# A change to a kernel

A Trainium2 kernel in Tile. Each change is traced through the code before it is run; then its result is given, and at the end why.

## The inputs

From the reference program:

~~~python
D_MODEL = 1024
BATCH = 1
SEQ = 2048
DEPTH = 1
D_MIX = 2 * D_MODEL
A_HEADS = 16
A_HEAD_DIM = 64
A_WIDTH = A_HEADS * A_HEAD_DIM
A_ROT_DIM = A_HEAD_DIM // 4
DILATED_PATTERNS = ((128, 1), (512, 4), (2048, 16))
MLA_HEADS = 8
MLA_Q_RANK = 256
MLA_KV_RANK = 128
MLA_NOPE_DIM = 64
MLA_ROPE_DIM = 32
MLA_V_DIM = 64
MLA_WIDTH = MLA_HEADS * MLA_V_DIM
N_MEM = 256
MEM_HEADS = 4
MEM_HEAD_DIM = 128
MEM_WIDTH = MEM_HEADS * MEM_HEAD_DIM
ROPE_THETA = 500000.0
Q_BLOCK = 128
NORM_EPS = 1e-5
NEG_INF = -1e30
DEEPNORM_ALPHA = (2 * DEPTH) ** 0.25
DEEPNORM_BETA = (8 * DEPTH) ** -0.25
IN_SPLITS = (A_WIDTH, A_WIDTH, A_WIDTH, A_WIDTH,
             MLA_Q_RANK, MLA_KV_RANK, MLA_ROPE_DIM, MLA_WIDTH,
             MEM_WIDTH, MEM_WIDTH)
D_IN = sum(IN_SPLITS)
kernel_name = "hymba_dilated_mla_memory_deepnorm"
_first_inputs = setup_inputs
_narrow_inputs = setup_inputs
~~~

The reference program's inputs, by name, type and shape:

~~~text
x: float32 [1, 2048, 1024]
mem: float32 [1, 256, 1024]
positions: int32 [1, 2048]
g_emb: float32 [1024]
b_emb: float32 [1024]
w_in: float32 [1, 1024, 6048]
g_cq: float32 [1, 256]
g_ckv: float32 [1, 128]
w_uq: float32 [1, 256, 768]
w_ukv: float32 [1, 128, 1024]
w_mem_kv: float32 [1, 1024, 1024]
g_out_a: float32 [1, 1024]
g_out_b: float32 [1, 512]
g_out_m: float32 [1, 512]
w_out: float32 [1, 2048, 1024]
g_post: float32 [1, 1024]
b_post: float32 [1, 1024]
~~~

## The kernel

This version passes the check below. Parts that the changes do not touch are left out, as marked.

~~~python
import math
from collections import deque
from contextlib import ExitStack
import concourse.bass as bass
import concourse.tile as tile
from concourse import mybir
from concourse.masks import make_identity
from concourse._compat import with_exitstack
F32 = mybir.dt.float32
F32R = mybir.dt.float32r
F16 = mybir.dt.float16
BF16 = mybir.dt.bfloat16
# ... lines 13 to 18 left out
S, D, P = 2048, 1024, 128
NT, NCH, NQ = S // P, D // P, S // 512
AH, AE = 16, 64
BH = 8
MH = 4
# ... lines 24 to 29 left out
B_QA, B_KA, B_G, B_V, B_MQ, B_C = 0, 8, 16, 32, 40, 44
# ... lines 31 to 37 left out
def two_pi_parts():
    import numpy as np
    parts, rest = [], 2.0 * math.pi
    for bits in (8, 8, 8):
# ... lines 42 to 44 left out
        parts.append(v)
        rest -= v
    parts.append(float(np.float32(rest)))
    return parts
@with_exitstack
def tile_layer(ctx: ExitStack, tc: tile.TileContext, x, mem, pos, invf, sgn, g_embT, b_embT, g_emb, b_emb, w_in,
               g_cqT, g_ckvT, w_uq, w_ukv, w_mkv, g_outT, w_out, g_post, b_post, out):
    nc = tc.nc
    dram = ctx.enter_context(tc.tile_pool(name="dram", bufs=1, space=DRAM))
    cpool = ctx.enter_context(tc.tile_pool(name="const", bufs=1))
    banks = {}
    def psum(stack, **kinds):
        for kind, (bufs, width) in kinds.items():
            pool = stack.enter_context(tc.tile_pool(name="ps_" + kind, bufs=bufs, space=PSUM, reuse_waits="tile"))
            banks[kind] = (pool, width)
    def bank(kind, dt=F32):
        pool, width = banks[kind]
        return pool.tile([P, (512 if dt == F32 else 1024) * width], dt, tag=kind, name="ps_" + kind)
    def ps_mm():
        return bank("mm")
    def ps_x(dt=F32):
        return bank("x", dt)
    def ps_o():
        return bank("o")
    def in_order(*more):
        return tc.manual_schedule(engines={mybir.EngineType.PE, *more})
    EALL = mybir.EngineType.SP, mybir.EngineType.Activation, mybir.EngineType.DVE, mybir.EngineType.Pool
    def scratch(name, shape, dt=F32):
        return dram.tile(shape, dt, name=name)
    qh_n = scratch("qh_n", [AH, AE, S], F16)
    q_r = scratch("q_r", [AH, 2 * AE, S], F16)
    k_n = scratch("k_n", [AH, 2 * AE, S + WRAP], F16)
    kh_r = scratch("kh_r", [AH, AE, S], F16)
    mraw = scratch("mraw", [AH, 48, P])
    mneg = scratch("mneg", [AH * 8, 256], F16)
    ascale_d = scratch("ascale_d", [P, AH])
    va_d = scratch("va_d", [AH // 2, S + WRAP, 258], F16)
# ... lines 82 to 97 left out
    vb_d = scratch("vb_d", [BH // 2, S, 258], F16)
    un_b = scratch("un_b", [1, BH * 64], BF16)
    ob_d = scratch("ob_d", [S, BH * 64])
    om_d = scratch("om_d", [S, MH * P])
    h_d = scratch("h_d", [S, D])
    mkv_d = scratch("mkv_d", [2 * MH, P, 2, 256])
# ... lines 104 to 107 left out
    ident_h = cpool.tile([P, P], F16, name="ident_h")
# ... lines 109 to 115 left out
    def rsqrt(pool, dst, var, tag, bufs=2, meanwhile=None):
# ... lines 117 to 119 left out
        if meanwhile is not None:
# ... lines 121 to 141 left out
    def mm3(ps, chunks, between=None):
        n = 3 * len(chunks)
        i = 0
        for sh, sl, mh, ml in chunks:
            if between is not None:
# ... lines 147 to 151 left out
    def step():
        if fill:
            f = fill.popleft()
            if f is not None:
# ... lines 156 to 176 left out
    def split_weights(pool, src, n, tag="w", raws=1, raw=None):
        if raw is None:
            raw = pool.tile([P, n], F32, tag=tag + "r", bufs=raws, name="w_raw")
        if src is not None:
            nc.sync.dma_start(out=raw, in_=src)
        wh = pool.tile([P, n], F32, tag=tag + "h", name="w_h")
        nc.scalar.copy(R(wh[:]), raw)
        wl = pool.tile([P, n], F32, tag=tag + "l", name="w_l")
        nc.gpsimd.tensor_tensor(out=R(wl[:]), in0=raw, in1=wh, op=ALU.subtract)
        return wh, wl
    def value_block(vpool, chunks, vnat, unscale, dst, w, vt_bufs=1, both=False):
        amax = vpool.tile([P, NQ], F32, tag="vmx", name="v_amax")
        vt = vpool.tile([P, S], F32, tag="vt", bufs=vt_bufs, name="v_t")
        for n in range(NQ):
            ps = chunks(n)
            nc.scalar.activation(vt[:, n * 512:(n + 1) * 512], ps, AF.Copy, scale=w.un)
# ... lines 193 to 202 left out
        vh = vpool.tile([P, S], F16, tag="vh", bufs=1, name="v_h")
        vl = vpool.tile([P, S], F16, tag="vl", bufs=1, name="v_l")
# ... lines 205 to 209 left out
        def turn(half, src, o):
            def go():
                pt = ps_x(F16)
# ... lines 213 to 218 left out
                else:
                    nc.scalar.copy(vo, pv)
                if half == 1 and o and dst is not None:
                    dst_t = dst.rearrange("(t p) c -> p t c", p=P)
                    nc.sync.dma_start(out=dst_t[:, 0:NT], in_=vnat[:].rearrange("p t h c -> p t (h c)"))
                    nc.sync.dma_start(out=dst_t[:, NT:], in_=vnat[:, 0:WRAP // P].rearrange("p t h c -> p t (h c)"))
            return go
        return [turn(half, src, o) for half in range(2) for src, o in ((vh, 0), (vl, 65))]
    early = ExitStack()
# ... lines 228 to 234 stand in the diff
        hc = [st.enter_context(tc.tile_pool(name=f"hT{n}", bufs=1)).tile([P, 2, NCH, 512], F16, name=f"hT{n}") for n, st in enumerate(hpools)]
        hh, hl = [t[:, 0] for t in hc], [t[:, 1] for t in hc]
        def row(pool, src, n, name, dt=F32):
            t = pool.tile([P, n], dt, bufs=1, name=name)
            nc.sync.dma_start(out=t, in_=AP(src, 0, [[0, P], [1, n]]))
# ... lines 240 to 243 left out
        def root_power(dst, src):
            y = wpool.tile([P, 1], F32, tag="rp", name="rp")
            nc.vector.tensor_scalar(out=y.bitcast(I32), in0=src.bitcast(I32), scalar1=-0.5, scalar2=float(0x5F3759DF + (14 << 23)),
                                    op0=ALU.mult, op1=ALU.add)
            nc.vector.tensor_scalar(out=dst.bitcast(I32), in0=y.bitcast(I32), scalar1=0x7F800000, scalar2=None, op0=ALU.bitwise_and)
        class Block:
            def __init__(self, b, aside=False):
                self.b, self.aside = b, aside
# ... lines 252 to 266 stand in the diff
                nc.tensor.matmul(ps[:, 8:9], ones_f, self.fro, start=True, stop=True, skip_group_check=True)
                self.ws = wpool.tile([P, 1], F32, tag="ws", name="ws")
# ... lines 269 to 275 stand in the diff
                nc.scalar.activation(self.wh, self.raw, AF.Copy, scale=self.ws)
            def low(self):
                if not self.aside:
                    nc.vector.scalar_tensor_tensor(out=self.wl, in0=self.raw, scalar=self.ws, in1=self.wh, op0=ALU.mult, op1=ALU.subtract)
                    return
                nc.scalar.activation(self.raw, self.raw, AF.Copy, scale=self.ws)
                nc.gpsimd.tensor_tensor(out=self.wl, in0=self.raw, in1=self.wh, op=ALU.subtract)
            def split(self):
                if self.fro is None:
                    self.square()
                if self.un is None:
                    self.scale()
                self.high()
                self.low()
                return self
            def parts(self, c):
                f = slice(c * P, (c + 1) * P)
                return self.wh[:, f], self.wl[:, f]
# ... lines 294 to 297 left out
        def meanwhile(n, *blocks):
            for f in (Block.load, Block.square, Block.split)[n:n + 1]:
# ... lines 300 to 308 left out
        def token_bound(gT, bT):
            t = nz.tile([P, 4], F32, bufs=1, name="tb")
            row1 = nz.tile([1, P + 1], F32, bufs=1, name="tb_row")
            one = nz.tile([P, P], F32, bufs=1, name="tb_one")
            nc.vector.memset(one, 1.0)
            j = nz.tile([P, NCH], F32, bufs=1, name="tb_j")
            nc.vector.tensor_reduce(out=t[:, 0:1], in_=gT, axis=AX.X, op=ALU.max, apply_absolute_value=True)
            nc.scalar.activation(j, bT, AF.Square, accum_out=t[:, 1:2])
# ... lines 317 to 321 left out
            nc.tensor.matmul(ps2[:, 1:2], one, t[:, 1:2], start=True, stop=True, skip_group_check=True)
            nc.scalar.activation(t[:, 2:3], ps2[:, 0:1], AF.Square)
            nc.vector.scalar_tensor_tensor(out=t[:, 3:4], in0=t[:, 2:3], scalar=float(D), in1=ps2[:, 1:2], op0=ALU.mult, op1=ALU.add)
            nc.vector.tensor_scalar(out=hbound, in0=t[:, 3:4], scalar1=2.0, scalar2=None, op0=ALU.mult)
            root_power(hs[:, 0:1], hbound[:])
# ... lines 327 to 338 stand in the diff
            for c in range(NCH):
                nc.tensor.matmul(ps[:, 0:1], sq[:, c * P:(c + 1) * P], ones_b, start=(c == 0), stop=(c == NCH - 1))
            if block is not None:
                block.scale(ps)
            t = nz.tile([P, 1], F32, tag="wsum", bufs=2, name="w_sum")
            nc.vector.tensor_copy(t, ps[:, 0:1])
            return t
# ... lines 346 to 349 left out
        def norm_of(raw, norm, block=None):
            head_sums(column_sums(squares(raw, block), block), norm)
        def power_of(i, a, b):
            n, p = norms[:, i, a:b], powers[:, i, a:b]
            if a == 0:
                t = nz.tile([P, 1], F32, tag="wpair", bufs=2, name="w_pair")
# ... lines 356 to 364 left out
        def query_scales():
            power_of(1, 0, 8)
            t = nz.tile([P, 8], F32, bufs=1, name="qs_t")
            m = nz.tile([P, 2], F32, bufs=1, name="qs_m")
# ... lines 369 to 372 left out
            pick = nz.tile([P, AH], F32, bufs=1, name="pick")
# ... lines 374 to 377 left out
            mb = nz.tile([P, P], F32, bufs=1, name="qs_mb")
# ... lines 379 to 381 left out
            af = nz.tile([P, AH], F32, bufs=1, name="qs_af")
            nc.vector.tensor_scalar(out=af, in0=ps[:, 0:AH], scalar1=AE ** -0.5 * 2.0 ** -24, scalar2=None, op0=ALU.mult)
            nc.sync.dma_start(out=ascale_d, in_=af)
        def to_r(t):
            return t.rearrange("p (j r) -> p r j", r=16)
# ... lines 387 to 392 stand in the diff
                if un is not None:
                    self.fold(un)
            def fold(self, un):
                scale = sk.tile([P, 1], F32, tag="st_sc", bufs=4, name="st_sc")
                nc.vector.tensor_tensor(out=scale, in0=self.scale, in1=un, op=ALU.mult)
                self.scale = scale[:]
            def rows(self, d, half=0):
                r0 = 64 * half + 8 * self.d8
                return d[:, r0:r0 + 8, :]
            def take(self, src, n):
                c = slice(n * 512, (n + 1) * 512)
                hi = sk.tile([P, 512], F16, tag="st_h", name="st_h")
                nc.scalar.activation(hi, src, AF.Copy, scale=self.scale)
                nc.sync.dma_start(out=self.rows(qh_n if self.is_q else k_n)[:, :, c], in_=hi)
# ... lines 407 to 415 stand in the diff
                else:
                    nc.vector.scalar_tensor_tensor(out=lo, in0=src, scalar=self.scale, in1=hi, op0=ALU.mult, op1=ALU.subtract)
                    nc.sync.dma_start(out=self.rows(k_n, 1)[:, :, c], in_=lo)
                    if n == 0:
                        nc.sync.dma_start(out=self.rows(k_n)[:, :, S:S + WRAP], in_=hi[:, 0:WRAP])
                        nc.sync.dma_start(out=self.rows(k_n, 1)[:, :, S:S + WRAP], in_=lo[:, 0:WRAP])
                if n == NQ - 1:
                    nc.sync.dma_start(out=self.rows(q_r, 1) if self.is_q else self.rows(kh_r), in_=self.hr)
                    if self.is_q:
                        nc.sync.dma_start(out=self.rows(q_r), in_=self.lr)
        def tables():
            with tc.tile_pool(name="tg", bufs=1, reuse_waits="tile", side="right") as p0:
# ... lines 428 to 457 left out
        def query_norms(*blocks):
            for d8 in blocks:
                raw = sk.tile([P, D], F32, tag="wq", bufs=1, name="w_raw")
                nc.sync.dma_start(out=raw, in_=w_in[B_QA + d8])
                norm_of(raw, norms[:, 1, d8:d8 + 1])
        def plain(is_q, blocks):
            for d8 in blocks:
                w = Block((B_QA if is_q else B_KA) + d8).load()
                if not is_q:
                    norm_of(w.raw, norms[:, 0, d8:d8 + 1], w)
# ... lines 468 to 474 stand in the diff
        def rotary(is_q):
            base = B_QA if is_q else B_KA
            wa, wb = (Block(base + i).load() for i in range(2))
            for i, w in enumerate((wa, wb)):
                if not is_q:
# ... lines 480 to 483 left out
            sa, sb = Sink(is_q, 0), Sink(is_q, 1)
            for n in range(NQ):
                tb = []
                for which in range(2):
                    t = ro.tile([P, 512], F32, tag=f"trg{which}", name="trg")
                    nc.sync.dma_start(out=t, in_=AP(trig_d[which], n * 512, [[0, 16], [S, 8], [1, 512]]))
                    tb.append(t)
# ... lines 491 to 493 left out
                if is_q and n == 1:
                    values0.append(Block(B_V).split())
                for first, u1, other, u2, op, sink in ((pa, wa.un, pb, wb.un, ALU.subtract, sa), (pb, wb.un, pa, wa.un, ALU.add, sb)):
# ... lines 497 to 503 left out
        def embed(p0):
            gT, bT = (p0.tile([P, NCH], F32, name=z) for z in ("gT", "bT"))
            xs, mvs, pts, two, sums, csum = {}, {}, {}, [], {}, {}
            def load(t):
                xs[t] = p0.tile([P, D], F32, tag="xt", bufs=6, name="xt")
                nc.sync.dma_start(out=xs[t], in_=x[t * P:(t + 1) * P, :])
            def spread(t):
                if t % 2 == 0:
                    mvs[t // 2] = p0.tile([P, 2, 2], F32, tag="mv", bufs=2, name="mv")
                layer_stats(p0, xs[t], mvs[t // 2][:, t % 2, :])
            def roots(t, n, meanwhile=None):
                ts, mv = slice(t, t + n), mvs[t // 2][:, t % 2:t % 2 + n, :]
                nc.vector.tensor_copy(stats[:, 0, ts], mv[:, :, 0])
                rsqrt(p0, stats[:, 1, ts], mv[:, :, 1], "rs", 2, meanwhile)
# ... lines 518 to 529 left out
            def split(i):
                g, n, half, c = place(i)
                hf, pt = p0.tile([P, 2, 256], F32, tag="hf", bufs=2, name="hf"), pts.pop(i)
                for k in range(2):
                    nc.scalar.activation(hf[:, k, :], pt[:, 256 * k:256 * k + 256], AF.Identity, bias=bT[:, c + k:c + k + 1],
                                         scale=gT[:, c + k:c + k + 1])
                nc.scalar.copy(hh[n][:, c:c + 2, half], hf)
                nc.gpsimd.tensor_tensor(out=hl[n][:, c:c + 2, half], in0=hf, in1=hh[n][:, c:c + 2, half], op=ALU.subtract)
# ... lines 538 to 544 stand in the diff
                        nc.tensor.matmul(sums[b][:, half], w, h[n][:, k, half], start=(i % 8 == 0 and k == 0 and j == 0),
                                         stop=(i % 8 == 7 and k == c + 1 and j == 2), skip_group_check=True)
                if i % 8 == 7:
                    sinks[b].take(sums[b][:], n)
            for t, src in ((gT, g_embT), (bT, b_embT)):
                nc.sync.dma_start(out=t, in_=src)
            load(0)
            load(1)
            two.append(Block(B_KA + 2).load())
# ... lines 554 to 570 stand in the diff
                g, k = i // 4 + 1, i % 4
                if g < 8:
                    if k == 0:
                        spread(2 * g)
                    if k == 1:
                        spread(2 * g + 1)
                if i < 32:
                    split(i)
                if g < 8:
                    if k == 1:
                        roots(2 * g, 2)
                    if k == 2:
                        normalise(2 * g)
# ... lines 584 to 604 stand in the diff
            powers = nz.tile([P, 2, 8], F32, bufs=1, name="powers")
            kscale = nz.tile([P, 8], F32, bufs=1, name="kscale")
            qscale = nz.tile([P, 8], F32, bufs=1, name="qscale")
            hbound = nz.tile([P, 1], F32, bufs=1, name="hbound")
            ones_b = nz.tile([P, 1], BF16, bufs=1, name="ones_b")
            same_head = nz.tile([P, P], F32, bufs=1, name="same_head")
            with tc.tile_pool(name="p0", bufs=1, side="right") as p0, in_order(*EALL):
# ... lines 612 to 618 stand in the diff
                with tc.tile_pool(name="sl", bufs=2, reuse_waits="tile", side="right") as sl:
                    plain(True, range(2, 8))
                    rotary(True)
        def gate_chunk(g, w, n, between):
            ps = project(w, n, between)
            sg = gz.tile([P, 512], F32, tag="sg", name="sg")
            nc.scalar.activation(sg, ps, AF.Silu, scale=w.un)
            (nc.gpsimd if 0 < g < 10 else nc.vector).tensor_scalar(out=sg, in0=sg, scalar1=gO[:, g:g + 1], scalar2=None, op0=ALU.mult)
            nc.sync.dma_start(out=gate_d[g * P:(g + 1) * P, n * 512:(n + 1) * 512], in_=sg)
        def gate_block(g, between, w, *after):
            after = [Block(b, g < 10) for b in after]
# ... lines 630 to 633 left out
        with tc.tile_pool(name="va", bufs=2, reuse_waits="tile", side="right") as va, in_order(*EALL):
            ws = [*values0, Block(B_V + 1).load(), *(Block(B_V + b) for b in range(2, 8)), *(Block(B_G + g) for g in range(2))]
            va.tile([P, S], F32, tag="vt", bufs=1, name="v_t")
            vn = [va.tile([P, NT, 2, 129], F16, bufs=1, name=f"va_n{i}") for i in range(2)]
            tiles, rows = {}, []
            scales = va.tile([P, 8], F32, bufs=1, name="v_sc")
            def begin():
                for t in vn:
                    nc.vector.memset(t[:, :, :, 64:65], 1.0)
                rows.extend((row(va, g_emb, D, "ge"), row(va, b_emb, D, "be")))
                for t in range(3):
                    load(t)
            def load(t):
                if t < NT:
                    tiles[t] = va.tile([P, D], F32, tag="hn", bufs=3, name="hn")
                    nc.sync.dma_start(out=tiles[t], in_=x[t * P:(t + 1) * P, :])
# ... lines 650 to 655 left out
            def store(t):
                nc.sync.dma_start(out=h_d[t * P:(t + 1) * P, :], in_=tiles.pop(t))
                load(t + 3)
# ... lines 659 to 667 left out
            def values(b, w, n):
                if n == 0:
                    ws[b + 2].load()
# ... lines 671 to 693 left out
        with tc.tile_pool(name="gm", bufs=2, reuse_waits="tile", side="right") as gm, in_order():
# ... lines 695 to 707 left out
            kz = [gm.tile([P, 2, S], F16, bufs=1, name=f"d1k{i}") for i in range(2)]
# ... lines 709 to 711 left out
            def load_pair(pair):
                qt, kt = gm.tile([P, S], F16, tag="d1q", name="d1q"), kz[pair % 2]
# ... lines 714 to 718 left out
            def maxima(pair):
                q, kt = got.pop()
                if pair + 1 < AH // 2:
                    got.append(load_pair(pair + 1))
# ... lines 723 to 725 left out
                for t in range(16):
                    a, b = max(0, 8 * t - 4), min(128, 8 * t + 12)
                    z = a - (8 * t - 4)
                    jobs.append((q[:, t * P:(t + 1) * P], kr[:, :, :, a:b], wm1[:, :, z:z + b - a]))
                for c in range(4):
                    for t in range(4):
# ... lines 732 to 734 left out
                        jobs.append((q[:, st:st + 509:4], kr[:, :, c:c + 13:4, a:b], wm2[:, :, z:z + b - a]))
                for r in range(16):
                    jobs.append((q[:, r:r + 2033:16], kr[:, :, r:r + 1, :], wm3))
                for i in (16 * p + t for t in range(16) for p in range(3)):
# ... lines 739 to 742 left out
                    for e in range(2):
                        junk = gm.tile([P, 256], BF16, tag="d1j", name="d1j")
                        nc.vector.tensor_tensor_reduce(out=junk[:, 0:n].rearrange("p (a b) -> p a b", a=rhs.shape[2]), in0=o[:, e], in1=mask,
                                                       scale=1.0, scalar=NEG, op0=ALU.add, op1=ALU.max,
                                                       accum_out=mc[:, 48 * e + i:48 * e + i + 1])
# ... lines 748 to 751 left out
                nc.scalar.copy(mr, pt[0:96, 0:P])
# ... lines 753 to 763 left out
        p1.enter_context(in_order())
        def memory_kv(p0):
# ... lines 766 to 768 left out
            for i in range(2):
                t = p0.tile([P, D], F32, tag="mwr", name="memr")
                nc.sync.dma_start(out=t, in_=mem[i * P:(i + 1) * P, :])
                mt.append(t)
            def turn_mem(c):
# ... lines 774 to 778 left out
                nc.scalar.copy(R(memh[:, c:c + 2, :]), pv)
                nc.vector.tensor_tensor(out=R(meml[:, c:c + 2, :]), in0=pv, in1=memh[:, c:c + 2, :], op=ALU.subtract)
            def finish(b, ps):
                t = p0.tile([P, 2, 256], F32, tag="mkv", bufs=2, name="mkv")
                if b < MH:
                    nc.scalar.copy(R(t[:, 0, :]), ps[:, 0:256])
# ... lines 785 to 788 left out
                nc.scalar.copy(vt, ps[:, 0:256])
                def turn():
# ... lines 791 to 793 left out
                    pv = pt[:, 0:256].rearrange("p (k e) -> p k e", k=2)
                    nc.scalar.copy(R(t[:, :, 0:P]), pv)
                    nc.vector.tensor_tensor(out=R(t[:, :, P:2 * P]), in0=pv, in1=t[:, :, 0:P], op=ALU.subtract)
                    nc.sync.dma_start(out=mkv_d[b], in_=t)
                fill.insert(2, turn)
# ... lines 799 to 805 stand in the diff
                    if i == 0:
                        got["ps"] = bank("o")
                    wh, wl = got["w"]
                    for c in range(2 * i, 2 * i + 2):
                        for j, (a, m) in enumerate(((wh, memh), (wh, meml), (wl, memh))):
                            nc.tensor.matmul(got["ps"][:, 0:256], R(a[:, c, :]), R(m[:, c, :]), start=(c == 0 and j == 0),
# ... lines 812 to 815 left out
            blocks = [block(b) for h in range(MH) for b in (MH + h, h)]
# ... lines 817 to 825 left out
        with tc.tile_pool(name="pm", bufs=2, reuse_waits="tile", side="right") as pm:
# ... lines 827 to 840 left out
            mx3 = pm.tile([P, 256], F16, bufs=1, name="mx3")
# ... lines 842 to 845 left out
        with tc.tile_pool(name="ma", bufs=2, reuse_waits="tile", side="right") as ma:
            scale = P ** -0.5
            def memory_chunk(h, n, kk, mv, qh, ql):
# ... lines 849 to 853 left out
                def scores(i):
# ... lines 855 to 862 left out
                    nc.scalar.activation(pr, sc[:, 0:256], AF.Exp, bias=nm[:, 1:2], scale=scale, accum_out=den)
                    nc.vector.reciprocal(rd[:, i:i + 1], den)
                    prs[i] = pr
                def turn(i):
# ... lines 867 to 871 left out
                    nc.scalar.copy(R(pth[:, :, qs]), pv)
# ... lines 873 to 893 left out
            for h in range(MH):
# ... lines 895 to 897 left out
                nc.sync.dma_start(out=mv, in_=mkv_d[MH + h])
                after = [Block(B_MQ + h + 1)] if h + 1 < MH else [Block(B_C + b) for b in range(2)]
                for n in range(NQ):
# ... lines 901 to 904 left out
                    nc.scalar.activation(R(qh[:]), ps, AF.Copy, scale=w.un)
                    nc.vector.scalar_tensor_tensor(out=R(ql[:]), in0=ps, scalar=w.un, in1=qh, op0=ALU.mult, op1=ALU.subtract)
# ... lines 907 to 912 left out
        with tc.tile_pool(name="cl", bufs=2, reuse_waits="tile", side="right") as cl:
# ... lines 914 to 928 left out
            for blocks, width, gain, dst in (((0, 1), 256, gq, (cqh_d, cql_d)), ((2,), 128, gk, (ckh_d, ckl_d))):
                after = Block(B_C + blocks[-1] + 1)
                def norm(n, raw, sqs, blocks=blocks, width=width, gain=gain, dst=dst):
                    c = slice(n * 512, (n + 1) * 512)
                    pss = ps_x()
                    for i, sq in enumerate(sqs):
                        nc.tensor.matmul(pss, ones, sq, start=(i == 0), stop=(i == len(sqs) - 1))
# ... lines 936 to 938 left out
                    nc.scalar.activation(ta, tb, AF.Square)
# ... lines 940 to 943 left out
                    for i in range(len(blocks)):
# ... lines 945 to 947 left out
                        nc.scalar.copy(R(ch[:]), cn)
# ... lines 949 to 952 left out
                for n in range(NQ):
                    raw, sqs = [], []
                    meanwhile(n, after)
                    for i, w in enumerate(ws):
                        ps = ready.pop(0) if ready else project(w, n, step)
                        cr = cl.tile([P, 512], F32, tag=f"cr{i}", bufs=3, name="cr")
                        nc.scalar.activation(cr, ps, AF.Copy, scale=w.un)
                        sq = cl.tile([P, 512], F32, tag=f"sq{i}", bufs=2, name="sq")
                        nc.scalar.activation(sq, ps, AF.Square, scale=w.un)
                        raw.append(cr)
                        sqs.append(sq)
                    fill.extend([None] * 3 + [lambda n=n, raw=raw, sqs=sqs, norm=norm: norm(n, raw, sqs)])
                ws = [after]
            sq = cl.tile([P, 4, P], F32, tag="cr0", bufs=3, name="wv_sq")
            nc.sync.dma_start(out=sq, in_=w_ukv[4:8].rearrange("b p r -> p b r"))
            nc.scalar.activation(sq, sq, AF.Square, scale=gk)
            def bounds():
                pt = ps_x()
                for b in range(4):
                    nc.tensor.matmul(pt[:, b:b + 1], sq[:, b, :], ones[:, 0:1], start=(b == 0), stop=(b == 3), skip_group_check=True)
# ... lines 973 to 984 left out
            fill.append(bounds)
            with tc.tile_pool(name="kr", bufs=2, reuse_waits="tile", side="right") as kr:
                w, after = ws[0], Block(B_G + 10)
                nc.vector.tensor_tensor(out=sg, in0=sg, in1=w.un, op=ALU.mult)
                for n in range(NQ):
# ... lines 990 to 994 left out
                    nc.vector.scalar_tensor_tensor(out=t1, in0=ps[0:32, :], scalar=w.un[0:32, :], in1=tb[0][0:32, :], op0=ALU.mult, op1=ALU.mult)
# ... lines 996 to 1001 left out
                    nc.scalar.copy(R(kh[:]), t1)
# ... lines 1003 to 1007 left out
        def value_set(pool):
            return [pool.tile([P, n, 258], F16, name=f"v{i}") for i, n in ((1, 16), (2, 16), (3, 16))]
# ... lines 1010 to 1027 left out
        def repeat_parts(h, i):
            ks, qs, q1, kk = sets[h % 2]
            c = slice(512 * (i % 4), 512 * (i % 4) + 512 + (WRAP if i == 3 else 0))
            if i < 4:
                nc.scalar.copy(kk[0:64, c], ks[0:64, c])
            else:
                nc.vector.tensor_copy(q1[0:64, c], qs[64:128, c])
        with tc.tile_pool(name="up", bufs=2, side="right", reuse_waits="tile") as up:
            def all_weights(src, n, blocks, name):
                hi = up.tile([P, blocks, n], F32, bufs=1, name=name + "h")
                lo = up.tile([P, blocks, n], F32, bufs=1, name=name + "l")
                for b in range(0, blocks, 512 // n):
                    part = slice(b, b + 512 // n)
                    raw = up.tile([P, 512 // n, n], F32, tag=tags.popleft(), name="w_raw")
                    nc.sync.dma_start(out=raw, in_=src[part].rearrange("b p n -> p b n"))
                    nc.scalar.copy(R(hi[:, part, :]), raw)
                    nc.gpsimd.tensor_tensor(out=R(lo[:, part, :]), in0=raw, in1=hi[:, part, :], op=ALU.subtract)
                return hi, lo
# ... lines 1046 to 1048 left out
            vn = [up.tile([P, 4, 2, 129], F16, bufs=1, name=f"vb_n{i}") for i in range(2)]
            for t in vn:
                nc.vector.memset(t[:, :, :, 64:65], 1.0)
            def split_store(src, dh, dl, engine):
                h = up.tile([P, 512], F32, tag="uh", name="uh")
                nc.scalar.copy(R(h[:]), src)
# ... lines 1055 to 1058 left out
            def up_chunk(n):
                c = slice(n * 512, (n + 1) * 512)
                lat = {}
                def load():
                    cq = up.tile([P, 4, 512], F32, tag="cq", bufs=1, name="cq")
                    ck = up.tile([P, 2, 512], F32, tag="ck", bufs=1, name="ck")
                    for i, d in enumerate((cqh_d, cql_d)):
                        nc.sync.dma_start(out=cq[:, 2 * i:2 * i + 2, :], in_=d[:, :, c].rearrange("i p s -> p i s"))
                    nc.sync.dma_start(out=ck[:, 0, :], in_=ckh_d[:, c])
                    nc.sync.dma_start(out=ck[:, 1, :], in_=ckl_d[:, c])
                    tb = up.tile([P, 2, 512], F32, tag="ut", bufs=1, name="ut")
                    for which in range(2):
                        nc.sync.dma_start(out=tb[:, which, :], in_=AP(trig_d[which], 8 * S + n * 512, [[0, 8], [S, 16], [1, 512]]))
                    lat.update(cq=cq, ck=ck, tb=tb)
                def up_q(b):
                    ps = ps_x() if b < 4 else bank("x")
# ... lines 1075 to 1098 left out
                def values(b):
                    ps = up_kv(4 + b)
                    vh = up.tile([P, 512], F16, tag="vh", name="vh")
                    nc.scalar.activation(vh, ps, AF.Copy, scale=vscale[:, 1, b:b + 1])
                    vl = up.tile([P, 512], F16, tag="vl", name="vl")
                    nc.vector.scalar_tensor_tensor(out=vl, in0=ps, scalar=vscale[:, 1, b:b + 1], in1=vh, op0=ALU.mult, op1=ALU.subtract)
                    lat["v", b] = vh, vl
                def turn(b):
                    pt = bank("o", F16)
# ... lines 1108 to 1112 left out
                    nc.scalar.copy(vnat[:, :, :, 0:64], pv[:, 0])
# ... lines 1114 to 1119 left out
                return [load, _, _, _, _, q[0], q[1], q[2], _, _, q[3], r[0], r[1], v[0], _, t[0], v[1], k[0], _, k[1], v[2], t[1], v[3], t[2],
# ... lines 1121 to 1125 left out
            two = [after]
            for g in range(10, 13):
                two = gate_block(g, pace, two[0], *((B_G + g + 1,) if g < 12 else (B_G + 14, B_G + 15)))
            drain()
        s0 = early.enter_context(ExitStack())
        sets[0] = head_set(s0.enter_context(tc.tile_pool(name="s0", bufs=1, side="right", reuse_waits="tile")), WRAP, F16)
        load_head(0)
        for n in (3, 0, 1, 2):
            for g, w in zip((14, 15), two):
                gate_chunk(g, w, n, step)
            if n == 3:
                hpools[3].close()
                vs0 = early.enter_context(ExitStack())
                vsets[0] = value_set(vs0.enter_context(tc.tile_pool(name="vs0", bufs=1, side="right", reuse_waits="tile")))
# ... lines 1140 to 1144 left out
    def probabilities(pool, ps, scale, lo_engine, hi_engine=None, bufs=(4, 6), pair=None, select=None):
        pf = pool.tile([P, W2], F32, tag="pf", bufs=bufs[0], name="pf")
        nc.scalar.activation(pf, ps, AF.Exp, bias=shift_t, scale=scale)
        ph, pl = pair or [pool.tile([P, W2], F16, tag=tag, bufs=bufs[1], name=tag) for tag in ("ph", "pl")]
        if select is not None:
            select(pf)
            if hi_engine is None:
                pipe.slow.append((pipe.n + 1.5, lambda: nc.scalar.activation(ph, pf, AF.Copy)))
            else:
                pipe.slow.append((pipe.n + 1.5, lambda: hi_engine.tensor_copy(ph, pf)))
            pipe.slow.append((pipe.n + 1.5, lambda: lo_engine.tensor_tensor(out=pl, in0=pf, in1=ph, op=ALU.subtract)))
            return ph, pl
        elif hi_engine is None:
# ... lines 1158 to 1160 left out
        pipe.later.append(lambda: lo_engine.tensor_tensor(out=pl, in0=pf, in1=ph, op=ALU.subtract))
# ... lines 1162 to 1168 left out
    class Pipeline:
# ... lines 1170 to 1177 left out
        def push(self, scores, values, hold=0):
# ... lines 1179 to 1187 left out
            self.wait.append((values, got))
            self.lows(hold)
            self.due(self.n + 0.75)
        def push_two(self, a, b):
            got = []
            for scores, values in (a, b):
                finish = scores()
                self.lows(0)
                got.append((values, finish()))
# ... lines 1197 to 1209 left out
    hq = ctx.enter_context(tc.tile_pool(name="hq", bufs=1))
    class Head:
# ... lines 1212 to 1226 left out
        def product(self, ps, t, n):
            if t % 4 == 0 and n == 0:
                self.mc = hq.tile([P, 4, NQ], F32, tag="lmc", name="lmc")
            nc.tensor.matmul(ps, R(self.qh[0:96, t * P:(t + 1) * P]), R(self.kh[0:96, n * 512:(n + 1) * 512]), start=True, stop=True)
        def max_step(self, m, i):
            t, n = 4 * m + i // NQ, i % NQ
            ps = ps_x()
            self.product(ps, t, n)
# ... lines 1235 to 1245 left out
    late = ctx.enter_context(ExitStack())
    m0 = late.enter_context(ExitStack())
# ... lines 1248 to 1250 left out
    def latent_units(h):
# ... lines 1252 to 1263 left out
        def unit(n, k2):
            c = slice(n * 512, (n + 1) * 512)
            early = h == n == 0 and k2 < 2
            def scores():
                ps = bank("s")
# ... lines 1269 to 1307 left out
        for n in range(NQ):
            for k2 in range(8):
                if (n, k2) == (0, 0 if h else 2):
                    begin()
                if h < 5 and n in (1, 2):
                    if k2 == 0:
                        raws.append(load_raw(la, len(woh), 1))
                    if k2 == 6:
                        high(wo0, raws.pop())
# ... lines 1317 to 1320 left out
    def maxima_ahead():
        for h in range(BH):
            for m in range(NQ):
                for i in range(16):
                    if 64 * h + 16 * m + i >= 16:
                        heads[h].max_step(m, i)
                        if i == 15:
                            heads[h].max_end()
                            ended.append((heads[h], m))
# ... lines 1330 to 1338 left out
    p3, ps3 = ctx.enter_context(ExitStack()), ExitStack()
    psum(ps3, s=(3, 2))
    sets[1] = head_set(p3.enter_context(tc.tile_pool(name="s1", bufs=1, reuse_waits="tile")), WRAP, F16)
    vs1 = p3.enter_context(tc.tile_pool(name="vs1", bufs=1, reuse_waits="tile"))
    vsets[1] = value_set(vs1)
    da = p3.enter_context(tc.tile_pool(name="da", bufs=2, reuse_waits="tile"))
# ... lines 1345 to 1379 left out
    def keep_in(u, pf, bare):
        lo, hi = 512 * bare[0], 512 * bare[-1] + 512
        if u >= 8:
            v = pf[:, lo:hi].rearrange("p (r i) -> p r i", i=P)
            for c in (1, -1):
                nc.gpsimd.affine_select(out=v, in_=v, pattern=[[0, (hi - lo) // P], [c, P]], base=64,
# ... lines 1386 to 1388 left out
        v = pf[:, lo:hi].rearrange("p (k h a b) -> p k h a b", h=2, a=shape[0], b=shape[1])
        for half, c in ((0, 1), (1, -1)):
            nc.gpsimd.affine_select(out=v[:, :, half], in_=v[:, :, half], base=0, channel_multiplier=-c,
                                    pattern=[[0, (hi - lo) // 256], [c * coef[0], shape[0]], [c * coef[1], shape[1]]],
# ... lines 1393 to 1404 left out
    class Out:
        def __init__(self, pair, e, g):
            self.pair, self.e, self.g, self.stage, self.n, self.po, self.lo = pair, e, g, stage[g][pair % STB[g]], 0, None, 0
        def add(self, items):
            if self.po is None:
# ... lines 1410 to 1420 left out
    def head_units(pair, e, vals):
# ... lines 1422 to 1424 left out
        def score(u, two):
            ps = bank("s")
            bare = BARE.get(u, ())
            select = (lambda pf: keep_in(u, pf, bare)) if bare else None
            for i, (blocks, mask) in enumerate(two):
# ... lines 1430 to 1432 left out
                for kt, qt in ((ks, qs), (kk, q1)):
                    c0 = 0
                    for n, key, q_ap in blocks:
# ... lines 1436 to 1440 left out
                        nc.tensor.matmul(o, kt[:, key], q, start=(i in bare and kt is ks and first), stop=(kt is kk and c0 == 512), skip_group_check=True)
# ... lines 1442 to 1452 left out
        def unit1(u):
            def scores():
                return score(u, [first1 if u == 0 else two1(4 * u), two1(4 * u + 2)])
            def values(pp):
                if u == 0:
                    kp = []
                    for i, t in enumerate(pp):
                        c = da.tile([P, P], F16, tag=f"kp{i}", name="kp")
# ... lines 1461 to 1503 left out
    def all_units():
        vals = vals0
        for h in range(AH):
# ... lines 1507 to 1521 left out
            else:
                lvp = late.enter_context(tc.tile_pool(name="lv", bufs=1, side="right", reuse_waits="tile"))
                lv.extend(lvp.tile([P, NT * 258], F16, name=f"lv{i}") for i in range(2))
                msets[0] = head_set(m0.enter_context(tc.tile_pool(name="m0", bufs=1, side="right", reuse_waits="tile")))
# ... lines 1526 to 1554 left out
    with ExitStack() as p4:
        EARLY = 10
        TURN0 = ((7, 3, 0), (7, 3, 1), (7, 3, 2), (7, 3, 3))
        fp = p4.enter_context(tc.tile_pool(name="fin", bufs=1, reuse_waits="tile"))
# ... lines 1559 to 1561 left out
        wo0 = p4.enter_context(tc.tile_pool(name="wo0", bufs=1, reuse_waits="tile"))
# ... lines 1563 to 1566 left out
        def load_raw(pool, c, bufs=2):
# ... lines 1568 to 1570 left out
        def high(pool, raw):
            woh.append(pool.tile([P, D], F32, name=f"woh{len(woh)}"))
            nc.scalar.copy(R(woh[-1][:]), raw)
        def low(pool, raw, engine):
            c = len(wol)
            wol.append(pool.tile([P, D], F32, name=f"wol{c}"))
            engine.tensor_tensor(out=R(wol[c][:]), in0=raw, in1=woh[c], op=ALU.subtract)
        y_of, gates = {}, {}
        class Prep:
            def __init__(self, t):
                self.t, self.rows = t, slice(t * P, (t + 1) * P)
            def load(self):
                t, W = self.t, AH * 65
                self.oa = oa = fp.tile([P, 2, AH, 65], F32, tag="oa", name="oa")
                nc.sync.dma_start(out=oa[:, 0], in_=AP(oa_d[0], t * P * W, [[W, 8], [8 * W, 16], [1, W]]))
                nc.sync.dma_start(out=oa[:, 1], in_=AP(oa_d[1], (512 * (t % 4) + t // 4) * W, [[64 * W, 8], [4 * W, 16], [1, W]]))
# ... lines 1587 to 1602 left out
            def two(self):
# ... lines 1604 to 1618 left out
            def squares(self, *groups):
                if not hasattr(self, "ss"):
                    self.ss = fp.tile([P, 4], F32, tag="ss", bufs=2, name="ss")
                for g in groups:
                    a, b = self.GROUPS[g]
                    junk = fp.tile([P, D], BF16, tag="junk", name="junk")
                    nc.scalar.activation(junk[:, 0:b - a], self.y[:, a:b], AF.Square, accum_out=self.ss[:, g:g + 1])
            def roots(self):
                ms = fp.tile([P, 3], F32, tag="ms", name="ms")
                nc.vector.tensor_scalar(out=ms[:, 0:1], in0=self.ss[:, 0:1], scalar1=1.0 / 1024, scalar2=None, op0=ALU.mult)
                nc.vector.tensor_scalar(out=ms[:, 1:3], in0=self.ss[:, 1:3], scalar1=1.0 / 512, scalar2=None, op0=ALU.mult)
                self.rs = fp.tile([P, 3], F32, tag="rsg", bufs=2, name="rsg")
                (rsqrt_bits if self.t == 0 else rsqrt)(fp, self.rs, ms, "rb" if self.t == 0 else "rf")
# ... lines 1632 to 1646 left out
        sums, done = {}, {}
# ... lines 1648 to 1664 left out
        la = la_pool.enter_context(tc.tile_pool(name="la", bufs=2, reuse_waits="tile"))
        msets[1] = head_set(m1.enter_context(tc.tile_pool(name="m1", bufs=1, reuse_waits="tile")))
        w0, waiting = [], []
        def low_pool():
            m0.close()
            w0.append(late.enter_context(tc.tile_pool(name="wl0", bufs=1, side="right", reuse_waits="tile")))
        def next_low(load):
            if waiting:
                low(w0[0], waiting.pop(), nc.gpsimd)
            if load:
                waiting.append(load_raw(la, len(wol), 1))
# ... lines 1676 to 1693 left out
        with in_order(*EALL):
# ... lines 1695 to 1699 left out
            wr = wr_pool.enter_context(tc.tile_pool(name="wr", bufs=1, side="right", reuse_waits="tile"))
# ... lines 1701 to 1756 left out
        rest = p4.enter_context(tc.tile_pool(name="wo1", bufs=1, reuse_waits="tile"))
        with in_order(*EALL):
# ... lines 1759 to 1771 left out
            yp = p4.enter_context(tc.tile_pool(name="y1", bufs=1, reuse_waits="tile"))
            ys.append([yp.tile([P, 2 * D], F32, name=f"y{i}_1") for i in "hl"])
# ... lines 1774 to 1798 left out
        for d8 in range(8):
# ... lines 1800 to 1837 left out
def kernel(**inputs):
# ... lines 1839 to 1843 left out
    args = [nc.dram_tensor(f"in_{n}_dram", a.shape, mybir.dt.from_np(a.dtype), kind="ExternalInput").ap() for n, a in arrays.items()]
    shape, dtype = _OUT
    args.append(nc.dram_tensor("out_0_dram", shape, mybir.dt.from_np(np.dtype(dtype)), kind="ExternalOutput").ap())
# ... lines 1847 to 1850 left out
~~~

## The check

Each version is built for the chip and then run in the instruction-level simulator with its race detector on. The run must end, and the outputs must be finite and agree with the reference within bounds. A version can fail by a data race, a semaphore race, a deadlock, NaN or inf, wrong values, a read of memory that it has not written, or a refusal by the build. The simulator fills memory that was never written with NaN and refuses most reads of bytes that still belong to an earlier tile. Tile gives a tile its slot at its first write; tiles of one tag take their slots in the order in which the code first writes them, while other ready work may be reordered; a deadlock over slots is found when the kernel is built.

## Change 1, to the kernel above

~~~diff
--- before.py
+++ after.py
@@ -228,7 +228,7 @@
     sets, msets, vsets = [None, None], [None, None], [None, None]
     with ExitStack() as p1:
         psum(p1, mm=(3, 1), x=(3, 1), o=(2, 1))
-        wpool = p1.enter_context(tc.tile_pool(name="w1", bufs=3, reuse_waits="tile"))
+        wpool = p1.enter_context(tc.tile_pool(name="w1", bufs=4, reuse_waits="tile"))
         gz = p1.enter_context(tc.tile_pool(name="gz", bufs=2, reuse_waits="tile"))
         gO = gz.tile([P, NT], F32, bufs=1, name="gO")
         hpools = [p1.enter_context(ExitStack()) for n in range(NQ)]
@@ -252,15 +252,16 @@
                 self.raw = self.fro = self.un = None
             def load(self):
                 if self.raw is None:
-                    self.raw = wpool.tile([P, D], F32, tag="wr", bufs=2, name="w_raw")
+                    self.raw = wpool.tile([P, D], F32, tag="wr", bufs=3, name="w_raw")
                 nc.sync.dma_start(out=self.raw, in_=w_in[self.b])
                 return self
-            def square(self, sq=None):
+            def square(self):
                 if self.raw is None:
                     self.load()
                 self.wl = wpool.tile([P, D], F16, tag="wl", name="w_l")
                 self.fro = wpool.tile([P, 1], F32, tag="fro", name="fro")
-                nc.scalar.activation(self.wl[:].bitcast(BF16) if sq is None else sq, self.raw, AF.Square, accum_out=self.fro)
+                self.sq = self.wl[:].bitcast(BF16)
+                nc.scalar.activation(self.sq, self.raw, AF.Square, accum_out=self.fro)
                 return self
             def scale(self, ps=None):
                 ps = ps or ps_x()
@@ -269,7 +270,7 @@
                 root_power(self.ws[:], ps[:, 8:9])
                 t = wpool.tile([P, 1], F32, tag="rp", name="rp")
                 nc.vector.reciprocal(t, self.ws)
-                self.un = wpool.tile([P, 1], F32, tag="un", bufs=4, name="un")
+                self.un = wpool.tile([P, 1], F32, tag="un", bufs=6, name="un")
                 nc.vector.tensor_tensor(out=self.un, in0=t, in1=hs[:, 1:2], op=ALU.mult)
             def high(self):
                 self.wh = wpool.tile([P, D], F16, tag="wh", name="w_h")
@@ -327,12 +328,13 @@
             nc.vector.reciprocal(hs[:, 1:2], hs[:, 0:1])
             for z in (gT, bT):
                 nc.vector.tensor_scalar(out=z, in0=z, scalar1=hs[:, 0:1], scalar2=None, op0=ALU.mult)
+        def row_of_squares():
+            return nz.tile([P, D], BF16, tag="wsq", bufs=1, name="w_sq")
         def squares(raw, block=None):
-            sq = nz.tile([P, D], BF16, tag="wsq", bufs=2, name="w_sq")
-            if block is None:
-                nc.scalar.activation(sq, raw, AF.Square)
-            else:
-                block.square(sq)
+            if block is not None:
+                return block.square().sq
+            sq = row_of_squares()
+            nc.scalar.activation(sq, raw, AF.Square)
             return sq
         def column_sums(sq, block=None):
             ps = ps_x()
@@ -387,6 +389,7 @@
         class Sink:
             def __init__(self, is_q, d8, un=None):
                 self.is_q, self.d8, self.un = is_q, d8, un
+                self.by_class = nc.scalar.copy
                 self.hr = None
                 self.lr = sl.tile([P, S], F16, tag="st_lr", name="st_lr") if is_q else None
                 self.scale = (qscale if is_q else kscale)[:, d8:d8 + 1]
@@ -407,9 +410,9 @@
                 if not self.is_q:
                     lo = sk.tile([P, 512], F16, tag="st_l", name="st_l")
                 if self.hr is None:
-                    self.hr = sk.tile([P, S], F16, tag="st_hr", name="st_hr")
+                    self.hr = sk.tile([P, S], F16, tag="st_hr", bufs=3, name="st_hr")
                 hr = self.hr[:].rearrange("p (r j) -> p r j", r=16)[:, :, n * 32:(n + 1) * 32]
-                nc.scalar.copy(hr, to_r(hi[:]))
+                self.by_class(hr, to_r(hi[:]))
                 if self.is_q:
                     lr = self.lr[:].rearrange("p (r j) -> p r j", r=16)[:, :, n * 32:(n + 1) * 32]
                     nc.vector.scalar_tensor_tensor(out=lr, in0=to_r(src), scalar=self.scale, in1=to_r(hi[:]), op0=ALU.mult, op1=ALU.subtract)
@@ -468,7 +471,7 @@
                     power_of(0, d8, d8 + 1)
                 w.split()
                 if not is_q:
-                    query_norms(2 * (d8 - 4), 2 * (d8 - 4) + 1)
+                    query_norms(*range(3 * (d8 - 5), min(8, 3 * (d8 - 4))))
                 sink = Sink(is_q, d8, w.un)
                 for n in range(NQ):
                     sink.take(project(w, n)[:], n)
@@ -538,7 +541,7 @@
             def product(i, b):
                 g, n, half, c = place(i)
                 if i % 8 == 0:
-                    sums[b] = bank(("mm", "o")[b])
+                    sums[b] = bank(("mm", "mm", "o")[b])
                 for k in (c, c + 1):
                     wh, wl = two[b].parts(k)
                     for j, (w, h) in enumerate(((wh, hh), (wh, hl), (wl, hh))):
@@ -554,17 +557,20 @@
             load(2)
             load(3)
             two.append(Block(B_KA + 3).load())
-            sinks = [Sink(False, d8) for d8 in (2, 3)]
+            sinks = [Sink(False, d8) for d8 in (2, 3, 4)]
+            for s in sinks:
+                s.by_class = nc.gpsimd.tensor_copy
             load(4)
+            two.append(Block(B_KA + 4).load())
             token_bound(gT, bT)
             bounds_begin()
             spread(0)
-            roots(0, 1, lambda: spread(1))
+            spread(1)
+            roots(0, 2)
             normalise(0)
             csum[0] = squares(two[0].raw, two[0])
-            roots(1, 1)
             normalise(1)
-            LAGS = (2, 4)
+            LAGS = (2, 5, 8)
             for i in range(32 + max(LAGS)):
                 if i < 32:
                     turn(i)
@@ -584,21 +590,29 @@
                         normalise(2 * g + 1)
                         for t in range(2 * g + 3, min(2 * g + 5, NT)):
                             load(t)
-                if i in (0, 2):
-                    k = i // 2
+                if i == 0:
+                    csum[0] = column_sums(csum[0], two[0])
+                    two[0].high()
+                    two[0].low()
+                if i in (1, 4):
+                    k = (i + 2) // 3
+                    csum[k] = squares(two[k].raw, two[k])
+                for b in range(3):
+                    if 0 <= i - LAGS[b] < 32:
+                        product(i - LAGS[b], b)
+                if i in (2, 5):
+                    k = (i + 1) // 3
                     csum[k] = column_sums(csum[k], two[k])
-                    two[k].high()
-                    two[k].low()
-                if i == 1:
-                    csum[1] = squares(two[1].raw, two[1])
-                if i in (4, 5):
-                    k = i - 4
+                if i in (3, 6):
+                    two[i // 3].high()
+                    two[i // 3].low()
+                if i in (4, 6, 7):
+                    k = {4: 0, 6: 1, 7: 2}[i]
                     head_sums(csum[k], norms[:, 0, 2 + k:3 + k])
                     power_of(0, 2 + k, 3 + k)
                     sinks[k].fold(two[k].un)
-                for b in range(2):
-                    if 0 <= i - LAGS[b] < 32:
-                        product(i - LAGS[b], b)
+                if i == 34:
+                    nc.gpsimd.memset(row_of_squares()[:, 0:2], 0.0)
         values0 = []
         with tc.tile_pool(name="nz", bufs=1, reuse_waits="tile", side="right") as nz, tc.tile_pool(name="sk", bufs=2, reuse_waits="tile", side="right") as sk:
             norms = nz.tile([P, 2, 8], F32, bufs=1, name="norms")
@@ -612,7 +626,7 @@
                 embed(p0)
             nc.sync.dma_start(out=gO, in_=g_outT)
             tables()
-            plain(False, range(4, 8))
+            plain(False, range(5, 8))
             with tc.tile_pool(name="ro", bufs=1, reuse_waits="tile", side="right") as ro:
                 rotary(False)
                 query_scales()
@@ -799,7 +813,7 @@
             def block(b):
                 got = {}
                 def weigh():
-                    raw = wpool.tile([P, D], F32, tag="wr", bufs=2, name="w_raw") if b in (MH, 0) else None
+                    raw = wpool.tile([P, D], F32, tag="wr", bufs=3, name="w_raw") if b in (MH, 0) else None
                     wh, wl = split_weights(p0, w_mkv[b], D, "mw", 2, raw)
                     got["w"] = wh[:].rearrange("p (c f) -> p c f", c=NCH), wl[:].rearrange("p (c f) -> p c f", c=NCH)
                 def part(i):
~~~

### Trace

1. Hunks in order.
   - `w1` default bufs 3 to 4: tags `wl`, `wh`, `fro`, `ws`, `rp`.
   - `wr` bufs 2 to 3. `square` loses its argument and always writes `self.wl` viewed as BF16, kept as `self.sq`.
   - `un` bufs 4 to 6.
   - `squares` returns the block's view, or a `wsq` tile (bufs 2 to 1) from `row_of_squares`.
   - `Sink.by_class` is added; `st_hr` gets bufs=3; the class copy goes through `by_class`.
   - `query_norms` is called with up to three blocks per key block.
   - `sums` banks become ("mm", "mm", "o").
   - `embed` handles three key blocks (2, 3, 4), LAGS (2, 5, 8), with a new schedule and one Pool memset at i == 34.
   - `plain(False, range(5, 8))`; the memory block's `wr` bufs becomes 3.

2. Does the block's `wl` hold two contents at once? `square` writes squares through `self.wl[:].bitcast(BF16)`, `column_sums` reads `sq[:, c * P:(c + 1) * P]`, and `low` then writes `out=self.wl`. F16 and BF16 are both 2 bytes, so [P, 1024] fits exactly. For block 0: square before the loop, matmul read at i=0, then `two[0].high()` and `two[0].low()` at i=0. Every reader of the squares precedes `low`, and it is the same tile, so Tile orders DVE's write after PE's read. `parts` is first used at i=2. In `plain`, `norm_of` squares and scales before `w.split()`, which skips both since `fro` and `un` are set. Closed by `if self.fro is None`.

3. The new schedule, each index by hand.
   - Squares: `if i in (1, 4)`, k=(1+2)//3=1 and (4+2)//3=2.
   - Column sums: i=2 gives k=1, i=5 gives k=2.
   - High and low: i=3 gives `two[1]`, i=6 gives `two[2]`.
   - Fold: i=4, 6, 7 give k=0, 1, 2.
   - First products: b=0 at i=2, b=1 at i=5, b=2 at i=8. Their weights were split at i=0, 3 and 6.
   - First takes: `i % 8 == 7` inside `product`, so loop i=9, 12, 15; the folds came at 4, 6, 7.
   - Last products: inner i=31 at loop i=33, 36, 39; the range is 32 + 8 = 40 trips, so 39 is reached.
   All writes precede their reads. `two[2]` is appended before the loop, and `sinks` has three entries.

4. Are the activations ready? A product at loop i uses index i-2, i-5 or i-8. `split(i)` for that index ran at least two trips earlier, and `hh[n]`, `hl[n]` are whole persistent tiles with no ring. Even where the last split is at i=31, the b=0 product at 33 follows it.

5. Can the manual order deadlock on slots? Inside `in_order(*EALL)` a cycle needs a tile whose later access comes after the first write of the tile that takes its slot.
   - `mm`, 3 slots: b=0 n=0 lives i=2..9, b=1 n=0 5..12, b=0 n=1 10..17, b=1 n=1 13..20. The fourth takes the slot freed at 9; the fifth, at 18, the one freed at 12. At most two are live.
   - `o`, 2 slots: 8..15, 16..23, 24..31, 32..39; one live.
   - `wsum`, 2 slots: written at i=0, 2 and 5. The third needs `csum[0]` consumed, and `head_sums(csum[0], ...)` runs at i=4. Closes with one trip to spare.
   - `wr`, 3 slots: three loads before the loop; the next load is in `plain`, after `low` at i=6.
   - `wl`, `wh`, 4 slots: three live through the loop, and the fourth goes to block 5. Block 6 takes one released at i=33 or later.
   - `un`, 6 slots: three, consumed by fold.
   - `st_sc`, bufs=4: three held by the sinks to their last take; the next sink takes the fourth.
   - `st_hr`, 3 slots: one per sink from n=0 to the DMA at n=3. With the pool's default of 2 this would have stuck; `bufs=3` closes it.
   - `st_h`, `st_l`: consumed within each take.
   The `turn` lines that pick the transpose bank are left out; `split(i)` pops that tile in the same trip, so it is short-lived.

6. PSUM accumulation. `start=(i % 8 == 0 and k == 0 and j == 0)` occurs once per bank tile. The Trainium skill's PSUM page says a first matmul clears the bits of the whole 2 KiB bank, and later ones overwrite where the bit is clear. The second half's columns therefore overwrite first and then add. The three sums are in different tiles, each a whole bank [P, 512] F32, so no start clears another's bits. `column_sums` and `scale` share one `x` bank as two finished groups; clearing bits there leaves data intact, as the same page says.

7. Is the Pool copy legal? `nc.gpsimd.tensor_copy` reads `to_r(hi[:])` and writes `hr`, both SBUF F16, [P, 16, 32] views. The PSUM page forbids Pool operands in PSUM; `src` is PSUM but it is read only by the `hi` activation and the DVE `lo` op. The Pool page warns of cores reading other cores' partitions in consecutive instructions; here every core copies its own partitions. The DMA of `self.hr` at n=3 follows the four copies through the tile. Positional (out, in) matches `hi_engine.tensor_copy(ph, pf)`.

8. The odd memset. `nc.gpsimd.memset(row_of_squares()[:, 0:2], 0.0)` writes a `wsq` tile nobody reads, on SBUF, BF16. Does it block the one slot? Its only accessor is itself, so it is released at once. The next `wsq` tile in `query_norms` is a new tile wholly written by `nc.scalar.activation(sq, raw, AF.Square)` before matmuls read it, so the zeros never reach a result.

9. Norm coverage. Key blocks 2, 3, 4 in `embed`, 5..7 in `plain`, 0 and 1 in `rotary`. Query norms: d8=5 gives 0..2, d8=6 gives 3..5, d8=7 gives 6..7; all eight before `query_scales()`. One `wsq` slot and one `wq` slot only serialise these.

10. Start of `embed`. `spread(0)`, `spread(1)`, then `roots(0, 2)` reads `mvs[0][:, 0:2]`, both written by the spreads. The shape is that of `roots(2 * g, 2)`, and `meanwhile` defaults to None. `load(4)` is the fifth of six `xt` slots. `hs` is written in `token_bound`, before `scale` reads it at i=0.

11. Space. `w1` grows by 4 KiB for `wr`, 2 KiB each for `wl` and `wh`, plus small columns; `sk` by 4 KiB; `nz` loses 2 KiB. That is about 10 KiB in the first phase and 8 KiB in later ones. `cpool` and several pools are left out, so no total can be formed. The printed parts (hT 64 KiB, `w1` about 28 KiB, `xt` 24 KiB, `sk` about 20 KiB) leave room below the roughly 208 KiB usable. Both printed allocations of `wr` carry bufs=3.

12. Weighing. The riskiest new access is `low` overwriting the bytes that held the squares, closed by `column_sums` preceding `low` on the same tile for all three blocks. Next is the `wsum` ring of two with three sums, closed by the head sum at i=4 before the write at i=5. The unseen space total remains the main doubt. The forecast is a pass.

Verdict before the run: it passes the check (chance of passing: 82 in 100).

### Result

The version passed the check. It also gave the right result on a Trainium2 chip.

## Why change 1 passed

A near version deadlocked:

~~~text
DeadlockException: Deadlock detected!
Tile w_raw_1639 (needed by I-1640, InstDMACopy from kernel.py::464) is waiting for a slot of tag 'wq' of pool 'sk' (bufs=1); all of that tag's slots are held by w_raw_1621.
Tile w_l_1811 (needed by I-1813, InstActivation from kernel.py::264) is waiting for a slot of tag 'wl' of pool 'w1' (bufs=4); all of that tag's slots are held by w_l_1587, w_l_226, w_l_294, w_l_374.
Tile w_raw_2242 (needed by I-2243, InstDMACopy from kernel.py::256) is waiting for a slot of tag 'wr' of pool 'w1' (bufs=3); all of that tag's slots are held by w_raw_1585, w_raw_1809, w_raw_2033.
[cut]
~~~

From that version to this one:

~~~diff
--- before.py
+++ after.py
@@ -411,5 +411,5 @@
                     lo = sk.tile([P, 512], F16, tag="st_l", name="st_l")
                 if self.hr is None:
-                    self.hr = sk.tile([P, S], F16, tag="st_hr", name="st_hr")
+                    self.hr = sk.tile([P, S], F16, tag="st_hr", bufs=3, name="st_hr")
                 hr = self.hr[:].rearrange("p (r j) -> p r j", r=16)[:, :, n * 32:(n + 1) * 32]
                 self.by_class(hr, to_r(hi[:]))
~~~

The closest risk was the `st_hr` ring. Each key sink creates `self.hr` at its first take and holds it until the DMA under `if n == NQ - 1`. With LAGS (2, 5, 8) the first takes fall at trips 9, 12 and 15, while sink 0's last take falls at trip 33, so three tiles are live together. `bufs=3` on `st_hr` gives each a slot.

The near version differs only there and falls back on the pool's `bufs=2`. At trip 15 the third sink's copy on Pool would need a slot that sink 0 frees only after its own copies at trips 17, 25 and 33. Under `in_order(*EALL)` those come later on the same engine, so the wait closes a cycle.

The printed message lists waits on `wq`, `wl` and `wr`. The four `wl` holders are likely the three embed blocks, whose products cannot finish, and the next block. The `st_hr` wait itself is not in the printed part, which is cut, but the one-line difference fixes the cause.

The deciding rule comes from the code and the build's slot check: in a fixed order, a tag needs as many slots as tiles that stay live before the first is released, where the first one's remaining accesses come later on the same engine as the write that waits for its slot.

The trace in hindsight. The forecast was right. Step 5 decided it: it counted three `st_hr` tiles, one per sink, from n=0 to the DMA at n=3, and said the default of 2 "would have stuck". The near run confirms that. Recounted: trips 9, 12, 15 for first takes, 33, 36, 39 for last products, `wsum` writes at 0, 2 and 5 with the first consumed at 4. Step 11 could form no space total; the build settles that the pools fit. Step 5 on the transpose bank and steps 3 to 6 on `place` rested on left-out lines, and step 12 named the `low` overwrite, the `wsum` ring and the space total but not the `st_hr` ring, which the near run broke.

To carry over. When a fixed-order software pipeline gains another staggered consumer, count for every tag how many tiles are live between the new consumer's first write and the oldest one's release, including tiles held across several chunks, and compare that with `bufs`.
